# A change to a kernel

A Trainium2 kernel in Tile. Each change is traced through the code before it is run; then its result is given, and at the end why.

## The inputs

From the reference program:

~~~python
D_MODEL = 1024
BATCH = 1
SEQ = 1024
DEPTH = 1
GRID_W = 64
CTX_LEN = 256
RET_HEADS = 8
RET_QK_DIM = 64
RET_V_DIM = 128
RET_QK_WIDTH = RET_HEADS * RET_QK_DIM
RET_V_WIDTH = RET_HEADS * RET_V_DIM
CHUNK = 128
ROPE_BASE = 10000.0
FOURIER_GROUPS = 4
FOURIER_GROUP_DIM = 128
FOURIER_WIDTH = FOURIER_GROUPS * FOURIER_GROUP_DIM
Q_OFF = 0
K_OFF = Q_OFF + RET_QK_WIDTH
V_OFF = K_OFF + RET_QK_WIDTH
G_OFF = V_OFF + RET_V_WIDTH
F_OFF = G_OFF + RET_V_WIDTH
IN_COLS = F_OFF + FOURIER_WIDTH
N_BRANCHES = 2
FFN_DIM = 2816
CONV_W = 3
N_MOD = 6
EPS = 1e-6
kernel_name = "hybrid_retention_fourier_convffn_dit_block"
_drawn_inputs = setup_inputs
def setup_inputs(seed: int = 0) -> dict:
    key = jax.random.key(seed)
    ks = jax.random.split(key, 24)
    def nrm(k, shape, scale):
        return jax.random.normal(k, shape, jnp.float32) * scale
    d = D_MODEL
    base_decay = jnp.log(-jnp.log1p(-(2.0 ** (-5.0 - jnp.arange(RET_HEADS, dtype=jnp.float32)))))
    return {
        "x": nrm(ks[0], (BATCH, SEQ, d), 1.0),
        "c": nrm(ks[1], (BATCH, d), 1.0),
        "ctx": nrm(ks[2], (BATCH, CTX_LEN, d), 1.0),
        "c_ctx": nrm(ks[3], (d,), 1.0),
        "w_mod": nrm(ks[4], (DEPTH, d, N_MOD * d), 0.5 * d ** -0.5),
        "b_mod": nrm(ks[5], (DEPTH, N_MOD * d), 0.01),
        "norm1_w": 1.0 + nrm(ks[6], (DEPTH, d), 0.05),
        "w_in": nrm(ks[7], (DEPTH, d, IN_COLS), d ** -0.5),
        "ret_decay_f": base_decay[None] + nrm(ks[8], (DEPTH, RET_HEADS), 0.1),
        "ret_decay_b": base_decay[None] + nrm(ks[9], (DEPTH, RET_HEADS), 0.1),
        "w_ret_out": nrm(ks[10], (DEPTH, RET_V_WIDTH, d), RET_V_WIDTH ** -0.5),
        "w_four_out": nrm(ks[11], (DEPTH, FOURIER_WIDTH, d), FOURIER_WIDTH ** -0.5),
        "w_branch_gate": nrm(ks[12], (DEPTH, d, N_BRANCHES * d), d ** -0.5),
        "b_branch_gate": nrm(ks[13], (DEPTH, N_BRANCHES * d), 0.01),
        "w_out": nrm(ks[14], (DEPTH, d, d), d ** -0.5),
        "norm2_w": 1.0 + nrm(ks[15], (DEPTH, d), 0.05),
        "w_up": nrm(ks[16], (DEPTH, d, 2 * FFN_DIM), d ** -0.5),
        "conv_w": nrm(ks[17], (DEPTH, CONV_W, 2 * FFN_DIM), CONV_W ** -0.5),
        "conv_b": nrm(ks[18], (DEPTH, 2 * FFN_DIM), 0.01),
        "w_down": nrm(ks[19], (DEPTH, FFN_DIM, d), FFN_DIM ** -0.5),
        "final_norm_w": 1.0 + nrm(ks[20], (d,), 0.05),
    }
def setup_inputs(seed=0):
    import zlib
    import numpy as np
    out = dict(_drawn_inputs(seed))
    spreads = {}
    factors = {'b_mod': 4.894, 'norm1_w': 4.289, 'b_branch_gate': 33.104, 'norm2_w': 3.36, 'conv_b': 8.0}
    for name, (base, spread) in spreads.items():
        noise = np.random.default_rng([zlib.crc32(name.encode()), seed]).standard_normal(out[name].shape)
        drawn = base * np.exp(spread * noise) if base else spread * noise
        out[name] = __import__('jax').numpy.asarray(drawn.astype(out[name].dtype))
    for name, factor in factors.items():
        out[name] = (out[name] * factor).astype(out[name].dtype)
    return out
~~~

## The kernel

This version passes the check below. Parts that the changes do not touch are left out, as marked.

~~~python
from contextlib import ExitStack
import concourse.bass as bass
import concourse.tile as tile
from concourse import mybir
from concourse.masks import make_identity
from concourse._compat import with_exitstack
F32 = mybir.dt.float32
F32R = mybir.dt.float32r
I32 = mybir.dt.int32
AF = mybir.ActivationFunctionType
ALU = mybir.AluOpType
PSUM = bass.MemoryType.PSUM
DRAM = bass.MemoryType.DRAM
P = 128
D = 1024
L = 1024
LC = 256
KD = D // P
NT = L // P
H = 8
QK = 64
FF = 2816
NF = FF // P
NH = NF // 2
EPS = 1e-6
GRID_W = 64
T4 = 17
ONACT = (1,1,0,0)
MODS = {"ctx": 1, "ret": 2, "gr": 2, "f": 1, "g": (1, 1, 1, 1, 1, 2, 3), "re": 1}
SUMS = ((0,), (1, 2), (3,), ())
ONPOOL = (3,5)
SPLIT_U = ((1, 0),)
LOG2E = 1.4426950408889634
MAGIC = 12582912.0
LN2_HI = -0.693359375
LN2_LO = 2.12194440e-4
EXP_C = [1.0, 0.5, 1.0 / 6, 1.0 / 24, 1.0 / 120, 1.0 / 720, 1.0 / 5040]
@with_exitstack
def tile_block(ctx: ExitStack, tc: tile.TileContext, a: dict, out: bass.AP):
    nc = tc.nc
    V, S, T, G = nc.vector, nc.scalar, nc.tensor, nc.gpsimd
    dma = nc.sync.dma_start
    def tt(out, in0, in1, op):
        V.tensor_tensor(out=out, in0=in0, in1=in1, op=op)
    def tsc(out, in0, s1, op0, s2=None, op1=None):
        if op1 is None:
            V.tensor_scalar(out=out, in0=in0, scalar1=s1, scalar2=None, op0=op0)
        else:
            V.tensor_scalar(out=out, in0=in0, scalar1=s1, scalar2=s2, op0=op0, op1=op1)
    def stt(out, in0, s, in1, op0, op1):
        V.scalar_tensor_tensor(out=out, in0=in0, scalar=s, in1=in1, op0=op0, op1=op1)
    ADD, SUB, MUL = ALU.add, ALU.subtract, ALU.mult
    edge = ctx.enter_context(tc.tile_pool(name="edge", bufs=1, side="right"))
    V.memset(edge.tile([P, 120], F32, name="edge"), 0.0)
    const = ctx.enter_context(tc.tile_pool(name="const", bufs=1))
    V.memset(const.tile([P, 40], F32, name="base"), 0.0)
    wps = ctx.enter_context(ExitStack())
    wp = wps.enter_context(tc.tile_pool(name="wp", bufs=2, side="right"))
    ops = ctx.enter_context(ExitStack())
    ap = ops.enter_context(tc.tile_pool(name="ap", bufs=4))
    dr = ctx.enter_context(tc.tile_pool(name="dr", bufs=1, space=DRAM))
    ident = const.tile([P, P], F32, name="ident")
    make_identity(nc, ident)
    silrow = const.tile([P, D], F32, name="silrow")
    modc = const.tile([P, 4, KD], F32, name="modc")
    sel = const.tile([P, 2], F32, name="sel")
    bmodc = const.tile([P, 6, KD], F32, name="bmodc")
    norms = const.tile([P, 2, KD], F32, name="norms")
    a1 = const.tile([P, KD, 2], F32, name="a1")
    b1 = const.tile([P, KD, 2], F32, name="b1")
    a2 = const.tile([P, KD], F32, name="a2")
    b2 = modc[:, 2, :]
    bbg = const.tile([P, 16], F32, name="bbg")
    convw = const.tile([P, 2 * NF, 3], F32, name="convw")
    convb = const.tile([P, 2 * NF], F32, name="convb")
    mhalf = const.tile([P, 4], F32, name="mhalf")
    epsc = const.tile([P, 1], F32, name="epsc")
    ycx = silrow[:, :LC]
    V.memset(mhalf, -0.5)
    V.memset(epsc, EPS)
    r_d = dr.tile([H, P, L], F32, name="r_d")
    sr_d = dr.tile([KD, P, L], F32, name="sr_d")
    sf_d = [dr.tile([P, L], F32, name=f"sf_d{m}") for m in range(KD)]
    f_d = [dr.tile([P, L], F32, name=f"f_d{g}") for g in range(4)]
    s_d = {n: [dr.tile([P, L], F32, name=f"{n}_d{q}") for q in range(2)] for n in ("s1", "s2", "s3", "s4")}
    z_d = [[dr.tile([P, L], F32, name=f"z_d{i}{q}") for q in range(4)] for i in range(2)]
    t_d = dr.tile([KD, P, L], F32, name="t_d")
    g_d = [dr.tile([1, L], F32, name=f"g_d{i}") for i in range(2)]
    def split(hi, lo, src):
        S.copy(hi, src)
        tt(lo, src, hi.bitcast(F32), SUB)
    def wload(w, i, name, scale=None, pool=None):
        hi, lo = ((pool or wp).tile([P, 2048], F32R, tag=f"w{n}", name=f"{name}{i}{n}") for n in ("hi", "lo"))
        for s in range(2):
            raw = wp.tile([P, 1024], F32, tag="wraw", bufs=3, name=f"{name}{i}r{s}")
            dma(raw, w[i, s])
            if scale is not None:
                tt(raw, raw, scale, MUL)
            c = slice(s * 1024, s * 1024 + 1024)
            split(hi[:, c], lo[:, c], raw)
        return hi, lo
    def wload_k(w, i, name, k=KD, scale=None, pool=None):
        return view(wload(w, i, name, scale, pool), "p (k n) -> p k n", k=k)
    def mm3(o, l, r, first, last):
        T.matmul(o, l[0], r[0], start=first, stop=False)
        T.matmul(o, l[0], r[1], start=False, stop=False)
        T.matmul(o, l[1], r[0], start=False, stop=last)
    def view(w, rest, **kw):
        return tuple(t.rearrange(rest, **kw) for t in w)
    def pick(w, *idx):
        return tuple(t[idx] for t in w)
    ALL = slice(None)
    def blk(i, n=P):
        return slice(i * n, i * n + n)
    pst = ctx.enter_context(ExitStack())
    pr = [pst.enter_context(tc.tile_pool(name="pr0", bufs=2, space=PSUM))]
    kps = ctx.enter_context(ExitStack())
    kp = kps.enter_context(tc.tile_pool(name="kp", bufs=1, space=PSUM))
    rcount = [0]
    def mmt(name):
        return pm[0].tile([P, 1024], F32, tag="mm", name=name)
    halves = []
    def half():
        if not halves:
            for i in (0, 1):
                ps = rt(f"half{i}")
                halves.extend((ps[:, :256], ps[:, 256:]))
        halves.append(halves.pop(0))
        return halves[-1]
    pm = []
    def rt(name):
        rcount[0] += 1
        return pr[rcount[0] % len(pr)].tile([P, 512], F32, tag="r", name=name)
    def mod_cols(pool, sil, w, j):
        ps = half()
        for s in range(2):
            raw = pool.tile([P, 1024], F32, tag="mraw", bufs=8, name=f"m1_{j}r{s}")
            dma(raw, w[j, s])
            for q in range(4):
                T.matmul(ps[32 * q:32 * q + 32, :], sil[:, 4 * s + q, :], raw[:, blk(q, 256)],
                         start=(s == 0), stop=(s == 1), tile_position=(0, 32 * q))
        rows = pool.tile([P, 256], F32, tag="mrows", bufs=2, name=f"m1_{j}rows")
        S.copy(rows, ps)
        pc = ps[:, 0:4]
        for b in range(2):
            T.matmul(pc[:, 2 * b:2 * b + 2], rows[:, blk(b)], sel, start=True, stop=True)
        tsc(a1[:, j, :], pc[:, 0:2], bmodc[:, 0, j:j + 1], ADD, 1.0, ADD)
        tsc(a1[:, j, :], a1[:, j, :], norms[:, 0, j:j + 1], MUL)
        tsc(b1[:, j, :], pc[:, 2:4], bmodc[:, 1, j:j + 1], ADD)
    def mod_dot(i):
        raw = wp.tile([P, 1024], F32, tag="wraw", bufs=3, name=f"mt{i}")
        dma(raw, a["wmT"][i])
        q, j = divmod(i, KD)
        acc = const.tile([P, 2], F32, tag="modh", bufs=2, name=f"mh{i}")
        for h in range(2):
            c = blk(h, 512)
            V.scalar_tensor_tensor(out=raw[:, c], in0=raw[:, c], scalar=1.0, in1=silrow[:, c], op0=MUL, op1=MUL,
                                   accum_out=acc[:, h:h + 1])
        stt(modc[:, q, j:j + 1], acc[:, 0:1], acc[:, 1:2], bmodc[:, 2 + q, j:j + 1], ADD, ADD)
        if j == KD - 1:
            if q == 1:
                stt(a2, modc[:, 1, :], 1.0, norms[:, 1, :], ADD, MUL)
            elif q != 2:
                ps = rt(f"gt{q}")
                T.transpose(out=ps[0:KD, 0:P], in_=modc[:, q, :], identity=ident)
                row = const.tile([KD, P], F32, tag="grow", name=f"gr{q}")
                S.copy(row, ps[0:KD, 0:P])
                dma(g_d[q // 3].rearrange("a (k p) -> (a k) p", p=P), row)
    def t2(pool, name, n=512, dt=F32, tag="t2"):
        return pool.tile([P, 512], dt, tag=tag, bufs=T2[tag], name=name)[:, :n]
    def expo(dst, x, pool, n, shift, lim):
        t1, tr, ti = (t2(pool, f"e{c}", n, dt, "t2b") for c, dt in (("k", F32), ("r", F32), ("i", I32)))
        tsc(x, x, -lim, ALU.max, 88.0, ALU.min)
        tsc(t1, x, LOG2E, MUL, MAGIC, ADD)
        tsc(t1, t1, -MAGIC, ADD)
        stt(tr, t1, LN2_HI, x, MUL, ADD)
        stt(tr, t1, LN2_LO, tr, MUL, ADD)
        tsc(ti, t1, 127.0 + shift, ADD)
        V.tensor_single_scalar(ti, ti, 23, op=ALU.logical_shift_left)
        tsc(t1, tr, EXP_C[6], MUL)
        for c in EXP_C[5::-1]:
            stt(t1, t1, c, tr, ADD, MUL)
        stt(dst, t1, 1.0, ti.bitcast(F32), ADD, MUL)
    def rstd_bc(pool, ones, slices, n, name, y=None):
        ps = half()
        for k in range(KD):
            sq = t2(pool, f"sq{name}{k}", n)
            q = 32 * (k % 4)
            S.activation(sq, slices[k], AF.Square)
            T.matmul(ps[q:q + 32, :n], ones[:, 0:32], sq, start=(k < 4), stop=(k >= 4), tile_position=(0, q))
        part = t2(pool, f"pt{name}", n)
        S.copy(part, ps[:, :n])
        T.matmul(ps[:, :n], ones[:, 128:256], part, start=True, stop=True)
        if y is None:
            y = pool.tile([P, n], F32, name=f"y{name}")
        u, v = (t2(pool, f"{c}{name}", n) for c in "uv")
        S.activation(y, ps[:, :n], AF.Abs_reciprocal_sqrt, bias=epsc, scale=1.0 / D)
        tsc(v, ps[:, :n], 1.0 / D, MUL, EPS, ADD)
        tt(u, y, y, MUL)
        tt(u, u, v, MUL)
        tsc(u, u, -0.5, MUL, 1.5, ADD)
        tt(y, y, u, MUL)
        return y
    def h_slice(src, y, hi, lo, k, col, on_act):
        m, b = a1[:, k, col:col + 1], b1[:, k, col:col + 1]
        if on_act:
            tt(src, src, y, MUL)
            S.activation(src, src, AF.Identity, bias=b, scale=m)
            split(hi, lo, src)
        else:
            stt(src, src, m, y, MUL, MUL)
            S.activation(hi, src, AF.Identity, bias=b)
            stt(lo, src, b, hi.bitcast(F32), ADD, SUB)
    hT = [tuple(ap.tile([P, KD, 512], F32R, tag="A", name=f"h{t}{n}") for n in "hl") for t in range(2)]
    T2 = {"t2": 5}
    with tc.tile_pool(name="sp", bufs=1) as sp:
        xh = [sp.tile([P, KD, 512], F32, name=f"xh{t}") for t in range(2)]
        ccs = sp.tile([P, KD, 2], F32, name="ccs")
        sil = sp.tile([P, KD, 32], F32, name="sil")
        ones = sp.tile([P, 256], F32, name="ones")
        V.memset(sil, 0.0)
        dma(ccs, a["cc"])
        S.activation(sil[:, :, 0:2], ccs, AF.Silu)
        V.memset(ones[:, 0:128], 1.0)
        V.memset(ones[:, 128:256], 1.0 / 32)
        w0 = [None] * KD
        groups = [(g // 2, blk(g % 2, 256), (2 * g, 2 * g + 1)) for g in range(4)]
        def load_x(g):
            t, c, _ = groups[g]
            for q in range(2):
                dma(xh[t][:, blk(q, 4), c], a["xT"][2 * g + q].rearrange("p (k n) -> p k n", k=4))
        def x_slices(g):
            t, c, _ = groups[g]
            return [xh[t][:, k, c] for k in range(KD)]
        w0t = [tuple(wp.tile([P, 4, 512], F32R, tag=f"w{n}", name=f"w0{i}{n}") for n in ("hi", "lo")) for i in range(2)]
        def load_w0(q):
            raw = wp.tile([P, 1024], F32, tag="wraw", bufs=3, name=f"w0r{q}")
            dma(raw, a["w_qkv0"][q // 2, q % 2])
            raw = raw.rearrange("p (k n) -> p k n", k=2)
            for k in range(2):
                w0[2 * q + k] = pick(w0t[q // 2], ALL, 2 * (q % 2) + k)
            ks = slice(2 * (q % 2), 2 * (q % 2) + 2)
            split(w0t[q // 2][0][:, ks], w0t[q // 2][1][:, ks], raw)
        def k_step(k, n, ps):
            mm3(ps, pick(hT[n // 4], ALL, k, blk(n % 4)), w0[k], k == 0, k == KD - 1)
        def h_step(g, k):
            t, c, _ = groups[g]
            h_slice(xh[t][:, k, c], ys[g], hT[t][0][:, k, c], hT[t][1][:, k, c], k, 0, ONACT[g])
        def k_steps(g, k):
            for n in groups[g][2]:
                k_step(k, n, psk[n])
        def mod(k):
            if k < KD:
                mod_cols(sp, sil, a["wm1"], k)
                if k % 2 == 0:
                    load_w0(k // 2)
        def rms(g):
            c = groups[g][1]
            return rstd_bc(sp, ones, x_slices(g), c.stop - c.start, f"x{g}")
        psk = [kp.tile([P, 512], F32, name=f"pk{n}") for n in range(6)]
# ... lines 261 to 285 left out
        for k in range(1, KD):
# ... lines 287 to 295 left out
            if k == 4:
                cs = [sp.tile([P, 4, 256], F32, tag="mraw", bufs=8, name=f"cs{i}") for i in range(2)]
# ... lines 298 to 314 left out
    def f_proj(g):
        if g % 2 == 0:
            wf[:] = [wload_k(a["w_f"], g // 2, "wf")]
        ps = mmt(f"f{g}")
        for t in range(2):
            for k in range(KD):
                mm3(ps[:, blk(t, 512)], pick(wf[0], ALL, k, blk(g % 2)), pick(hT[t], ALL, k), k == 0, k == KD - 1)
        return ps
    with tc.tile_pool(name="rp", bufs=1) as rp:
        def t4(name, shape=(4, 256), dt=F32):
            return rp.tile([P, *shape], dt, tag="t4", bufs=T4, name=name)
# ... lines 326 to 328 left out
        s0_all = rp.tile([P, H, P], F32, name="s0_all")
        small = rp.tile([P, 2, 128], F32, name="small")
        dec, lg, expc = small[:, 0, 0:32], small[:, 0, 32:64], small[:, 0, 64:70]
        ropec = rp.tile([P, NT, 2, 32], F32, name="ropec")
        decm = rp.tile([P, 4, P], F32, name="decm")
# ... lines 334 to 338 left out
        def decay_tables(p):
            x = t2(rp, f"dx{p}", tag="t2b")
            tab = rp.tile([P, 4, P], F32, tag="tab", bufs=1, name=f"tab{p}")
            for i in range(2):
                h = 2 * p + i
                tsc(x[:, blk(i)], decm[:, 0, :], lg[:, h:h + 1], MUL)
                stt(x[:, blk(i)], decm[:, 1, :], lg[:, 8 + h:9 + h], x[:, blk(i)], MUL, ADD)
                tsc(x[:, blk(2 + i)], decm[:, 2 + i, :], lg[:, 24 + 2 * p + i:25 + 2 * p + i], MUL)
            expo(tab.rearrange("p a b -> p (a b)"), x, rp, 512, -3, 84.0)
            for i in range(2):
                stt(tab[:, i, :], ident, 0.125, tab[:, i, :], MUL, ADD)
            return tab
# ... lines 351 to 364 left out
        def ctx_proj(wk, name):
            ps = rt(name).rearrange("p (n c) -> p n c", n=2)
            for n in range(2):
                for k in range(KD):
                    mm3(ps[:, n, :], pick(hc[k // 4], ALL, k % 4, blk(n)), wk(k), k == 0, k == KD - 1)
            return ps
# ... lines 371 to 385 left out
        def retention(p, qkr, vt, tab, sg):
# ... lines 387 to 423 left out
            for t in range(2):
# ... lines 425 to 440 left out
                for i in range(2):
                    h = 2 * p + i
                    st = rp.tile([P, 4, 6], F32, tag="st", bufs=2, name=f"st{h}{t}")
                    mv = rp.tile([P, 4, 2], F32, tag="mv", bufs=2, name=f"mv{h}{t}")
                    rs = rp.tile([P, 4], F32, tag="rst", bufs=2, name=f"rst{h}{t}")
                    nm = rp.tile([P, 4], F32, tag="nm", bufs=2, name=f"nm{h}{t}")
# ... lines 447 to 467 left out
        def gate_proj(p, w):
            sg = []
            for i in range(2):
                ps = mmt(f"g{p}{i}")
                for t in range(2):
                    for k in range(KD):
                        mm3(ps[:, blk(t, 512)], pick(w, ALL, k, blk(i)), pick(hT[t], ALL, k), k == 0, k == KD - 1)
                sg.append(t4(f"sg{p}{i}", (L,)))
                S.activation(sg[i], ps, AF.Silu)
            return sg
        def qkv_tiles(p):
            return [t4(f"qkr{p}{t}") for t in range(2)], [t4(f"v{p}{t}") for t in range(2)]
# ... lines 480 to 488 left out
        pm.append(pst.enter_context(tc.tile_pool(name="pm", bufs=2, space=PSUM)))
        pr.append(pst.enter_context(tc.tile_pool(name="pr1", bufs=2, space=PSUM)))
# ... lines 491 to 510 left out
        def run_mods(n):
            for _ in range(min(n, len(mods))):
                mod_dot(mods.pop(0))
        for p in range(4):
            w = wload_k(a["w_v"], p, "wvc")
            ctx_state(p, lambda k: pick(w, ALL, k))
            run_mods(MODS["ctx"])
        def sums_k(k):
            A11, A12, A21, A22 = ([v[:, k + 4 * h].bitcast(F32) for v in hT[t]] for t in range(2) for h in range(2))
            s = {n: rp.tile([P, 512], F32, tag="sq", bufs=3, name=f"{n}_{k}") for n in s_d}
            def comb(n, x, *terms):
                for op, y in terms:
                    tt(s[n], x, y, op)
                    x = s[n]
                G.dma_start(s_d[n][k // 2][:, blk(k % 2, 512)], s[n])
            comb("s1", A21[0], (ADD, A22[0]), (ADD, A21[1]), (ADD, A22[1]))
            comb("s2", s["s1"], (SUB, A11[0]), (SUB, A11[1]))
            comb("s3", A11[0], (SUB, A21[0]), (ADD, A11[1]), (SUB, A21[1]))
            comb("s4", A12[0], (SUB, s["s2"]), (ADD, A12[1]))
        retention(0, qkr, vt, tab, sg)
        for k in SUMS[0]:
            sums_k(k)
        for p in range(1, 4):
# ... lines 534 to 548 left out
            retention(p, qkr, vt, tab, sg)
            for k in SUMS[p]:
                sums_k(k)
            run_mods(MODS["ret"])
        for t, n in ((bbg, "bbg"), (convw, "convw"), (convb, "convb")):
            dma(t, a[n])
        w = view(wload(a["w_bg"], 0, "wbr"), "p (j k n) -> p j k n", j=2, k=KD)
        for j in range(2):
            m, ps = 4 * j, mmt(f"gr{4 * j}")
            for t in range(2):
                for k in range(KD):
# ... lines 560 to 562 left out
            G.dma_start(sr_d[m], sr)
        run_mods(MODS["gr"])
        for g in range(2):
            f = t4(f"fc{g}", (L,))
            S.copy(f, f_proj(g))
            G.dma_start(f_d[g], f)
            run_mods(MODS["f"])
    def chain(ps, x, y, first):
        for k in range(4):
            for l, r in ((0, 0), (0, 1), (1, 0)):
                T.matmul(ps, x[:, l, k], y[r][:, k], start=(first and k == 0 and l + r == 0),
                         stop=(k == 3 and l == 1), skip_group_check=True)
    with tc.tile_pool(name="gp", bufs=1, reuse_waits="tile") as gp:
        def wide(name, dt=F32):
            return gp.tile([P, L], dt, tag="F", bufs=4, name=name)
        def rows(name, dt=F32):
            return gp.tile([P, L], dt, tag="c", bufs=4, name=name)
        def t5(name):
            return gp.tile([P, 512], F32, tag="T", bufs=4, name=name)
# ... lines 582 to 584 left out
        for n in ("s2", "s1", "s3"):
            h = gp.tile([P, 2, 4, 512], F32R, name=f"g{n}")
            hops[n] = h[:, 0], h[:, 1]
        fourc = gp.tile([P, 1664], F32, name="fourc")
        cdft = gp.tile([P, 256], F32, name="cdft")[:, 0:129]
        x64 = gp.tile([P, 128], F32, name="x64")[:, 0:20].rearrange("p (a b) -> p a b", b=4)
        dma(fourc, a["fourc"])
        dma(cdft, a["cdft"])
        def s_load(n):
            for q in range(2):
                raw = wide(f"{n}r{q}").rearrange("p (k n) -> p k n", k=2)
                dma(raw, s_d[n][q].rearrange("p (k n) -> p k n", k=2))
                split(hops[n][0][:, 2 * q:2 * q + 2], hops[n][1][:, 2 * q:2 * q + 2], raw)
# ... lines 598 to 604 left out
        def wpair(i, n, tag):
            return wp.tile([P, 2, 2, 512], F32R, tag=tag, name=f"gw{n}{i}")
        def both(t, src):
            split(t[:, :, 0], t[:, :, 1], src)
            return [t[:, j].rearrange("p l (k n) -> p l k n", k=4) for j in range(2)]
        def g_load(i, s):
            graw[i, s] = wp.tile([P, 1024], F32, tag="wraw", bufs=3, name=f"gw{i}r{s}").rearrange("p (h n) -> p h n", h=2)
            dma(graw[i, s], a["w_bg"][i, s].rearrange("p (h n) -> p h n", h=2))
        def g_first(i):
            g_load(i, 0)
            b11, b21 = both(wpair(i, "a", "whi"), graw[i, 0])
            ps = mmt(f"gx{i}")
            gbank[i] = ps[:, 0:512], ps[:, 512:]
            chain(gbank[i][0], b11, hops["a11"], True)
            chain(gbank[i][1], b21, hops["a12"], True)
# ... lines 620 to 649 left out
        def g_out(i, cs):
            for j in range(2):
                m = i % 4 + 4 * j
                c = 8 * (i // 4) + m
                S.activation(cs[j], cs[j], AF.Sigmoid, bias=bbg[:, c:c + 1])
                G.dma_start(sf_d[m] if i // 4 else sr_d[m], cs[j])
        def spectra(g):
            if g % 2 == 0:
                Xs.append(gp.tile([P, 9, P], F32, tag="X", name=f"X{g // 2}"))
            X = Xs[-1]
            f, eo, F = wide(f"f{g}"), wide(f"eo{g}"), wide(f"F{g}")
            dma(f, f_d[g])
            def fold(src, n, c):
                tt(F[:, c + 1:c + n], src[:, 1:n], src[:, 2 * n - 1:n:-1], SUB)
                tt(F[:, c + n:c + 2 * n - 1], src[:, 1:n], src[:, 2 * n - 1:n:-1], ADD)
                S.copy(F[:, c:c + 1], src[:, 0:1])
                S.copy(F[:, c + 2 * n - 1:c + 2 * n], src[:, n:n + 1])
# ... lines 667 to 677 left out
            C, SN = cdft[:, 0:65], cdft[:, 65:129]
# ... lines 679 to 693 left out
        OC, OS, DC, DS, DD, EC, ES = 0, 512, 1024, 1152, 1280, 1408, 1536
        def mirror(ks):
            for k0, step, n, c in ks:
                yield SUB, slice(k0, 512, step), slice(c, c + n)
                yield ADD, slice(L - k0, 512, -step), slice(c, c + n)
        def transform(pr_):
            X = Xs[pr_]
# ... lines 701 to 739 left out
        def place(zn):
            for i in range(2):
                for g in range(4):
                    r = 64 * (g % 2)
                    G.dma_start(z_d[i][2 * (g // 2) + 1][r:r + 1, :], zn[i][g:g + 1, :].bitcast(F32))
# ... lines 745 to 750 left out
        for i in range(1, 8):
# ... lines 752 to 756 left out
            steps[i - 1]()
            run_mods(MODS["g"][i - 1])
        z = [ap.tile([P, 4, L], F32R, tag="A", name=f"z{n}") for n in "hl"]
        for k in range(4):
# ... lines 761 to 775 left out
    pr[:] = [ctx.enter_context(tc.tile_pool(name="px", bufs=8, space=PSUM, reuse_waits="tile"))]
    x2_d = [dr.tile([P, L], F32, name=f"x2_d{n}") for n in range(NT)]
    h_d = [dr.tile([P, L], F32, name=f"h_d{n}") for n in range(4)]
    p_d = [[dr.tile([P, 512], F32, name=f"p_d{q}_{j}") for j in range(NH)] for q in range(7)]
    bp = ops.enter_context(tc.tile_pool(name="bp", bufs=3, reuse_waits="tile"))
    def big(pool, name):
        return pool.tile([P, KD, 512], F32R, tag="A" if pool is ap else "B", name=name)
    def pair(pool, name):
        return pool.tile([P, 2, 4, 512], F32R, tag="A" if pool is ap else "B", name=name)
    def hop_pair(pool, name):
        t = pair(pool, name)
        return t[:, 0], t[:, 1]
    def load_r(t):
        r = tuple(big(ap, f"r{t}{n}") for n in "hl")
        for q in range(4):
            raw = wp.tile([P, 1024], F32, tag="wraw", bufs=3, name=f"rraw{t}{q}")
            raw = raw.rearrange("p (h n) -> p h n", h=2)
            hs = slice(2 * q, 2 * q + 2)
            dma(raw, r_d[hs, :, blk(t, 512)].rearrange("h p n -> p h n"))
            split(r[0][:, hs, :], r[1][:, hs, :], raw)
        return r
    def sum_sq(junk, src, ss, i):
        S.activation(junk, src, AF.Square, accum_out=ss[:, i:i + 1])
    def rms_rstd(ss):
        tt(ss[:, 0:1], ss[:, 0:1], ss[:, 1:2], ADD)
        tsc(ss[:, 0:1], ss[:, 0:1], 1.0 / D, MUL, EPS, ADD)
        G.tensor_tensor(out=ss[:, 0:1], in0=ss[:, 0:1], in1=mhalf[:, 0:1], op=ALU.pow)
        return ss[:, 0:1]
    def ssq(name):
        return const.tile([P, 2], F32, tag="ssq", bufs=8, name=f"ssq{name}")
# ... lines 806 to 809 left out
    def wop(i, name, src, t=None):
        t = t or fw.tile([P, 2, 4, P], F32R, tag="op", bufs=8, name=f"w{name}{i}")
        split(t[:, 0], t[:, 1], src)
        wops[i, name] = t
    def up_load(i, s, raw=None):
        raw = raw or fw.tile([P, 2, 4, P], F32, tag="raw", bufs=3, name=f"u{i}r{s}")
        dma(raw.rearrange("p a k n -> p (a k n)"), a["w_up"][i, s])
        wops[i, s] = raw
    def up_prep0(i):
        wop(i, "b11", wops[i, 0][:, 0])
        wop(i, "b21", wops[i, 0][:, 1])
    def up_first(i):
        bank[i, "x"], bank[i, "z"] = rt(f"x{i}"), rt(f"z{i}")
        chain(bank[i, "x"], wops[i, "b11"], hops["a11"], True)
        chain(bank[i, "z"], wops[i, "b21"], hops["a12"], True)
# ... lines 825 to 839 left out
    with tc.tile_pool(name="mp", bufs=2, reuse_waits="tile") as mp:
        g1 = mp.tile([P, L], F32, tag="g1", bufs=1, name="g1")
        dma(g1, g_d[0].partition_broadcast(P))
        def xn(name, shape=(2, 512)):
            return mp.tile([P, *shape], F32, tag="xn", bufs=6, name=name)
        def wo_mm(ps, y, w, q, n, first, last):
            for k in range(4):
                mm3(ps, pick(y, ALL, 4 * q + k, blk(n)), pick(w, ALL, k), first and k == 0, last and k == 3)
        def wo_out(ps, d, i, ss):
            tt(ps, ps, g1[:, blk(i, 512)], MUL)
            tt(d, d, ps, ADD)
            sum_sq(ps, d, ss, i)
        xrs = {}
        def norm(t, n, acc, ss):
            dma(x2_d[4 * t + n], acc)
            xrs[t, n] = xn(f"xr{t}{n}", (L,))
            S.mul(xrs[t, n], acc, rms_rstd(ss))
# ... lines 857 to 869 left out
            def hop(name, src):
                split(hops[name][0][:, :, blk(n)], hops[name][1][:, :, blk(n)], src)
# ... lines 872 to 890 left out
        for t in range(2):
            y = tuple(big(ap if t == 0 else bp, f"y{t}{n}") for n in "hl")
            for i in range(4):
# ... lines 894 to 898 left out
                for j in range(2):
                    ps = rt(f"re{t}{i}{j}")
                    for k in range(KD):
                        mm3(ps, pick(w, ALL, k, blk(j)), pick(r, ALL, k), k == 0, k == KD - 1)
# ... lines 903 to 905 left out
                    if t == 0:
                        run_mods(MODS["re"])
                    if t == 1 and i < 2:
                        hops_out(0, 2 * i + j)
            acc = [mp.tile([P, L], F32, tag="acc", bufs=4, name=f"acc{4 * t + n}") for n in range(4)]
# ... lines 911 to 933 left out
            def wo_half(h, ns, qs, ws, done):
                pns = {n: rt(f"wo1{h}{n}") for n in ns}
                for q in qs:
                    for n in ns:
                        wo_mm(pns[n], y, ws[q], q, n, q == qs[0], q == qs[1])
                        if q == qs[1]:
                            wo_out(pns[n], acc[n][:, blk(h, 512)], h, sqs[n])
                            if done:
                                norm(t, n, acc[n], sqs[n])
            def wo_load(h):
                return [wload_k(a["w_out"], 2 * h + q, "wo1", 4) for q in range(2)]
# ... lines 945 to 950 left out
            raw = wp.tile([P, 1024], F32, tag="wraw", bufs=3, name="uraw")
            dma(raw, a["w_up"][order[0], 0])
            for j, b in enumerate(("b11", "b21")):
                op = mp.tile([P, 2, 4, P], F32R, tag="acc", bufs=4, name=f"first{b}")
# ... lines 955 to 958 left out
            fw = ops.enter_context(tc.tile_pool(name="fw", bufs=1, side="right", reuse_waits="tile"))
# ... lines 960 to 964 left out
        spare = [mp.tile([P, 2, 4, P], F32, tag="acc", bufs=4, name=f"spare{i}") for i in range(3)]
# ... lines 966 to 970 left out
    with tc.tile_pool(name="ff", bufs=1, reuse_waits="tile") as ff:
        def t5(i, n):
            return ff.tile([P, 4, P], F32, tag="T", bufs=4, name=f"{n}_{i}")
        def up_mm(i):
            x, z, y = bank[i, "x"], bank[i, "z"], rt(f"y{i}")
            ca, cv = (ff.tile([P, L], F32, tag="c", bufs=4, name=f"c{n}{i}") for n in "av")
# ... lines 977 to 990 left out
        def conv(i, ca, cv):
            u = []
            for j, c in ((0, ca), (1, cv)):
                ch = i + NF * j
                tl = ff.tile([P, L], F32, tag="t", bufs=4, name=f"t{i}{j}")
                S.activation(tl, c, AF.Identity, bias=convb[:, ch:ch + 1], scale=convw[:, ch, 1:2])
                stt(tl[:, 1:], c[:, :-1], convw[:, ch, 0:1], tl[:, 1:], MUL, ADD)
                stt(tl[:, :-1], c[:, 1:], convw[:, ch, 2:3], tl[:, :-1], MUL, ADD)
                u.append(tl)
            S.activation(u[0], u[0], AF.Gelu_apprx_tanh)
            tt(u[0], u[0], u[1], MUL)
            return u[0]
        def sums(j, pa, pb):
# ... lines 1004 to 1007 left out
            if j < NH - 1:
                s1, s2, s3 = (ff.tile([P, 512], F32, tag="s", bufs=2, name=f"s{q}_{j}") for q in range(1, 4))
# ... lines 1010 to 1020 left out
        def t5s(i):
            return [t5(i, f"t{q}") for q in range(1, 5)]
        def down_first(k):
            raw = fw.tile([P, 2, 512], F32, tag="raw", bufs=3, name=f"d0raw{k}")
            dma(raw[:, 0], p_d[0][k])
            dma(raw[:, 1], a["w_down"][0, k])
            if k % 2 == 0:
                first.append(pair(bp if k == 4 else ap, f"first{k}"))
            op = first[k // 2][:, k % 2]
            split(op[:, 0:2], op[:, 2:4], raw)
# ... lines 1031 to 1048 left out
    with tc.tile_pool(name="dp", bufs=1, reuse_waits="tile") as dp:
        def dop(tag, name, src):
            t = early.pop(tag, None) or dp.tile([P, 2, 512], F32R, tag=tag, bufs=4, name=name)
            split(t[:, 0], t[:, 1], src)
            return t[:, 0], t[:, 1]
        def a_op(q, k):
            raw = early.pop("pr", None) or dp.tile([P, 512], F32, tag="pr", bufs=8, name=f"pr{q}{k}")
            dma(raw, p_d[q][k])
            return dop("oa", f"oa{q}{k}", raw)
        def step(ps, x, y, first, ns):
            for n in ns:
                for l, r in ((0, 0), (0, 1), (1, 0)):
                    T.matmul(ps[n], x[l][:, blk(n)], y[r], start=(first and l + r == 0), stop=(l == 1),
                             skip_group_check=True)
        N4, K = range(4), range(NH)
        raws, early = {}, {}
        def alloc(*nk):
            for n, k in nk:
                raws[n, k] = dp.tile([P, 512], F32, name=f"d{n}_{k}")
        def draw(n, k):
            dma(raws[n, k], a["w_down"][n, k])
        early["oa"] = dp.tile([P, 2, 512], F32R, tag="oa", bufs=4, name="oa04")
        c = [[dp.tile([P, 512], F32, name=f"c{q}{n}") for n in N4] for q in range(3)]
        for k in range(0, NH, 2):
            d3 = dp.tile([P, 2, 512], F32, tag="d3", bufs=8, name=f"d3_{k}")
            raws[3, k], raws[3, k + 1] = d3[:, 0], d3[:, 1]
        early["ob"] = dp.tile([P, 2, 512], F32R, tag="ob", bufs=4, name="ob04")
        alloc(*((1, k) for k in range(8)))
        early["pr"] = dp.tile([P, 512], F32, tag="pr", bufs=8, name="pr04")
        alloc(*((0, k) for k in (*range(8, NH), *range(8))), *((2, k) for k in K), (1, 8), (1, 9), (1, 10))
        X = [rt(f"dx{n}") for n in N4]
# ... lines 1080 to 1086 left out
        Y = [rt(f"dy{n}") for n in N4]
# ... lines 1088 to 1101 left out
        g2 = dp.tile([P, L], F32, name="g2")
        fnw = dp.tile([P, L], F32, name="fnw")
# ... lines 1104 to 1107 left out
        def tmp(name):
            ring.append(ring.pop(0))
            return ring[-1]
        def add_x2(n, q, h, square=True):
            if n not in x2s:
                x2 = dp.tile([P, 2, 512], F32, tag="d3", bufs=8, name=f"x2_{n}")
                x2s[n] = x2.rearrange("p a b -> p (a b)")
                dma(x2s[n], x2_d[n])
                sss[n] = ssq(f"f{n}")
            cs = blk(q, 512)
            t = tmp(f"ot{n}{q}{square}") if square else h
            tt(t, h, g2[:, cs], MUL)
            tt(x2s[n][:, cs], x2s[n][:, cs], t, ADD)
            if square:
                sum_sq(t, x2s[n][:, cs], sss[n], q)
        def final(n):
            rs = rms_rstd(sss[n])
            for q in range(2):
                cs = blk(q, 512)
                t = tmp(f"out{n}{q}")
                stt(t, x2s[n][:, cs], rs, fnw[:, cs], MUL, MUL)
                dma(out[blk(n), cs], t)
# ... lines 1130 to 1146 left out
        Z = [rt(f"dz{n}") for n in N4]
# ... lines 1148 to 1170 left out
def _layouts(x, c, ctx, c_ctx, w_mod, b_mod, norm1_w, w_in, ret_decay_f, ret_decay_b, w_ret_out, w_four_out,
# ... lines 1172 to 1174 left out
    C = np.ascontiguousarray
    def cols(w, idx):
        kt = w.shape[0] // P
        s = w[:, idx].reshape(kt, P, len(idx)).transpose(1, 0, 2).reshape(P, 2, -1)
        return s.transpose(1, 0, 2)
    def chunks(w, groups):
        return C(np.stack([cols(w, g) for g in groups]))
    def rng(a, n):
        return np.arange(a, a + n)
    o = {}
    xs, cx = x[0], ctx[0]
    o["xT"] = C(xs.T.reshape(2, 4, P, 4, 256).transpose(3, 0, 2, 1, 4).reshape(8, P, 1024))
    o["xn"] = C(xs.reshape(NT, P, D))
# ... lines 1188 to 1240 left out
    def dft(ll, kk, n, fn):
        return fn(2 * np.pi * ((ll[:, None] * kk[None, :]) % n) / n)
# ... lines 1243 to 1257 left out
def kernel(**inputs):
# ... lines 1259 to 1264 left out
    aps = {n: nc.dram_tensor(n, v.shape, mybir.dt.from_np(v.dtype), kind="ExternalInput").ap()
           for n, v in arrays.items()}
    out = nc.dram_tensor("out", (L, D), F32, kind="ExternalOutput").ap()
# ... lines 1268 to 1272 left out
~~~

## The check

Each version is built for the chip and then run in the instruction-level simulator with its race detector on. The run must end, and the outputs must be finite and agree with the reference within bounds. A version can fail by a data race, a semaphore race, a deadlock, NaN or inf, wrong values, a read of memory that it has not written, or a refusal by the build. The simulator fills memory that was never written with NaN and refuses most reads of bytes that still belong to an earlier tile. Tile gives a tile its slot at its first write; tiles of one tag take their slots in the order in which the code first writes them, while other ready work may be reordered; a deadlock over slots is found when the kernel is built.

## Change 1, to the kernel above

~~~diff
--- before.py
+++ after.py
@@ -26,8 +26,8 @@
 GRID_W = 64
 T4 = 17
 ONACT = (1,1,0,0)
-MODS = {"ctx": 1, "ret": 2, "gr": 2, "f": 1, "g": (1, 1, 1, 1, 1, 2, 3), "re": 1}
-SUMS = ((0,), (1, 2), (3,), ())
+MODS = {"ctx": 0, "ret": 3, "gr": 2, "f": 1, "g": (0, 0, 0, 0, 0, 4, 6), "re": 1}
+SUMS = ((), (0, 1), (2, 3), ())
 ONPOOL = (3,5)
 SPLIT_U = ((1, 0),)
 LOG2E = 1.4426950408889634
~~~

### Trace

1. The diff, hunk by hunk.
   - `MODS`: "ctx" 1 to 0, "ret" 2 to 3, and "g" from `(1, 1, 1, 1, 1, 2, 3)` to `(0, 0, 0, 0, 0, 4, 6)`. "gr", "f" and "re" stay. It moves calls of `mod_dot`, which touch tags `wraw`, `modh`, `grow` and "r", the tile `modc`, and DRAM `g_d`.
   - `SUMS`: from `((0,), (1, 2), (3,), ())` to `((), (0, 1), (2, 3), ())`. It moves `sums_k`, which touches tag `sq` and `s_d`.

2. SUMS. Does every k still run once? `retention(0, ...)` is now followed by none, p=1 by k=0 and 1, p=2 by k=2 and 3, p=3 by none. All four k are covered, so `s_d[n][k // 2][:, blk(k % 2, 512)]` gets both halves of q=0 and q=1.
   - Tag `sq` has bufs=3 and four tiles per k. s4 is the fourth and can take s1's slot; s1 is last read by `comb("s2", s["s1"], ...)` and its own DMA, both before s4 in code. No cycle.
   - `hT` lives in `ap`, whose stack `ops` outlives the loop, and `s_load` comes later in `gp`. This hunk closes.

3. MODS, how much work exists. `q, j = divmod(i, KD)` with KD=8, and `modc` is `[P, 4, KD]`, so there are 4*8 = 32 columns, i = 0..31. The line that builds `mods` is left out.
   - Old calls: ctx 4 trips x 1 = 4; ret p=1..3, 3 x 2 = 6; gr 2; f 2 x 1 = 2; g 1+1+1+1+1+2+3 = 10; re, t=0 only, 4 x 2 x 1 = 8. Sum 32, exactly the 32 columns.
   - New calls: ctx 0; ret 3 x 3 = 9; gr 2; f 2; g 4+6 = 10; re 8. Sum 31.
   
4. Can something else drain the remaining entry? `run_mods` pops `min(n, len(mods))`, which protects against too many calls, not too few. Every key of `MODS` has a printed call site, and these already account for all 32 old columns. Lines near the calls are left out and a flush there cannot be excluded, but no printed line performs one. On the printed lines one entry stays in `mods`.

5. Which entry stays, and who reads it? If the list is ascending (its order is unseen), pops run as follows: ret 0..8, gr 9..10, f 11..12, g 13..22, re 23..30. Entry 31 is never popped.
   - i=31 is q=3, j=7. Only there does `if j == KD - 1` take the `elif q != 2` branch that transposes `modc[:, 3, :]` and runs `dma(g_d[q // 3]..., row)` with index 1.
   - So `g_d[1]` has no writer. `g2 = dp.tile(...)` is declared and used by `tt(t, h, g2[:, cs], MUL)` in `add_x2`; its load is among the omitted lines, while the matching printed load is `dma(g1, g_d[0].partition_broadcast(P))`. A `g2` load from `g_d[1]` would read 1024 floats never written.
   - With another order the unpopped entry still leaves a `modc` column unwritten, or a `g_d` row or `a2` unproduced, and each has a consumer.

6. Timing of the other columns in ascending order. i=7 now runs in p=3 (ret reaches 9), so `g_d[0]` is written before `mp` loads `g1`. i=15 (`a2`) falls in the g loop. i=23 (last of `b2`) moves to the first "re" trip of t=0, before the t=0 accumulators that feed the second norm. These readers still follow their writers.

7. Do the larger bursts of 4 and 6 exhaust slots? Each `mod_dot` takes one `wraw` of 3 and finishes with it inside the call; `modh` has 2 and is read by the following `stt`. `g_load` may hold `wraw` tiles across the burst, and its later uses are left out; a held tile would need two companions to block all three slots, and the old code already ran bursts of 2 and 3 there. Nothing printed shows a cycle.
   - Is `silrow` still right when the dots are deferred? `ycx` aliases its first 256 columns, but the old code already ran dots in the ctx loop, so its final fill precedes all of the new calls.

8. Weighing. The sums hunk is harmless; the slot question is only a possibility. The count of 31 against 32 holds on every schedule, barring a hidden flush. The forecast is a read of memory that was never written, most likely `g_d[1]` on the way to `g2`; the same bytes would otherwise surface as NaN in the output.

Verdict before the run: it reads memory that it has not written, or goes out of bounds (chance of passing: 14 in 100).

### Result

The version produced NaN or inf.

~~~text
NonfiniteError: g_d1_125 has 131072 nan elements, 100%
~~~

## Trying a fix

Steps 3 to 5 found this: 31 calls for 32 columns. The message's g_d1_125 is likely `g_d[1]`, and 131072 is 128 partitions times 1024, its broadcast size for `g2`. One more call is needed; the last "g" burst restores 24 before "re".

~~~diff
--- before.py
+++ after.py
@@ -27,5 +27,5 @@
 T4 = 17
 ONACT = (1,1,0,0)
-MODS = {"ctx": 0, "ret": 3, "gr": 2, "f": 1, "g": (0, 0, 0, 0, 0, 4, 6), "re": 1}
+MODS = {"ctx": 0, "ret": 3, "gr": 2, "f": 1, "g": (0, 0, 0, 0, 0, 4, 7), "re": 1}
 SUMS = ((), (0, 1), (2, 3), ())
 ONPOOL = (3,5)
~~~

The calls now count 9 + 2 + 2 + 11 + 8 = 32, so index 31 is popped on the last "re" trip, as in the passing kernel, and `g_d[1]` is written. The new risk is the seventh dot in one burst over three `wraw` slots. Each dot ends its use before the next needs a slot, and the burst of 6 already built. A second fault hidden behind the NaN remains possible but unlikely. Chance of passing: 90 in 100.

The patched version passed the check.

The pass confirms that 32 calls suffice and that bursts of 4 and 7 find their slots; the patched version was not run on a chip. The patch cures the fault and gives up nothing of the change. The line that builds `mods` is left out; that index 31 stands last in it is inferred from the message, which names the row that only this index writes. The broadcast load for `g2` is also left out, and is inferred from the count of 131072. "gr" or an earlier "g" entry could have taken the call. The `SUMS` hunk was not tested alone.

## Why change 1 failed

The deciding rule is a count, taken from the code: each entry of `MODS` times its call-site trips must sum to at least the 32 columns, since `run_mods` pops `min(n, len(mods))` and nothing makes up a shortfall. Before the change the sum was exactly 4 + 6 + 2 + 2 + 10 + 8 = 32. A chip would be harmed too: `g_d[1]` would hold whatever was there before, and `add_x2` multiplies by `g2` (not run).

The trace in hindsight. Steps 3 to 5 decided it, and they hold.

Steps 4 and 5 rested on left-out lines: the building of `mods`, a possible flush, and the load of `g2`. The result settles two of these. No flush ran the remaining entry, and that entry was the one whose row the message names, as an ascending list gives. The broadcast load stays likely, not printed.

The last step forecast a read of unwritten memory and gave NaN in the output as another surface; the check reported NaN in `g_d1` itself, with the count of a broadcast read, and not in the output. The slot doubt in step 7 is settled by the patched version, which ran to the end with bursts of 4 and 7.

To carry over. When a schedule table that pops work from a list is rebalanced, multiply each entry by its call-site trips and compare the sum with the number of items. A `min(n, len(...))` guard protects against too many calls and does not catch a shortfall, and the last item's output is then never written.
